# A change to a kernel

A Trainium2 kernel in raw Bass. Each change is traced through the code before it is run; then its result is given, and at the end why.

## The inputs

From the reference program:

~~~python
D_MODEL = 1024
BATCH = 1
SEQ = 256
DEPTH = 2
MIX_WIDTH = D_MODEL
GDN_HEADS = 4
GDN_HEAD_DIM = 128
GDN_WIDTH = GDN_HEADS * GDN_HEAD_DIM
GDN_CONV = 4
GDN_CHUNK = 64
NSA_HEADS = 8
NSA_KV_HEADS = 2
NSA_HEAD_DIM = 64
NSA_WIDTH = NSA_HEADS * NSA_HEAD_DIM
NSA_KV_WIDTH = NSA_KV_HEADS * NSA_HEAD_DIM
CMP_LEN = 32
CMP_STRIDE = 16
CMP_HIDDEN = 2 * NSA_HEAD_DIM
SEL_BLOCK = 64
N_SELECT = 16
WINDOW = 512
Q_BLOCK = 128
ROPE_THETA = 500000.0
ROT_DIM = NSA_HEAD_DIM // 4
D_FF = 2816
N_ADA = 9
NORM_EPS = 1e-6
IN_SIZES = (3 * GDN_WIDTH, GDN_WIDTH, GDN_HEADS, GDN_HEADS,
            NSA_WIDTH, NSA_KV_WIDTH, NSA_KV_WIDTH, NSA_KV_WIDTH,
            NSA_KV_WIDTH, NSA_KV_WIDTH, NSA_KV_WIDTH, 3 * NSA_HEADS)
IN_WIDTH = sum(IN_SIZES)
N_MIXERS = 2
N_META = 16
BLOCK = 128
EPS = 1e-6
NEG_INF = -1e30
FOX_HEADS = 16
FOX_HEAD_DIM = D_MODEL // FOX_HEADS
FOX_IN = 3 * D_MODEL + FOX_HEADS
FOX_FORGET_BIAS = 2.0
HG_HEADS = 8
HG_KEY_DIM = 128
N_GROUPS = 4
TOP_K = 2
def setup_inputs(seed=0):
    out = dict(first_inputs(seed))
    for name, value in second_inputs(seed + 1).items():
        if name != "x":
            out[name + "_2"] = value
    return out
def setup_inputs(seed=0):
    import zlib
    import numpy as np
    out = dict(_drawn_inputs(seed))
    spreads = {}
    factors = {'norm_g': 2.789,
     'gdn_norm_g': 5.031,
     'cmp_pe_k': 4.696,
     'nsa_norm_g': 4.081,
     'fox_norm_2': 3.613,
     'fox_b_f_2': 2.75,
     'fox_q_norm_2': 4.021,
     'fox_k_norm_2': 7.068,
     'hg_norm_2': 3.996,
     'hg_b_f_2': 64.0,
     'hg_lb_logits_2': 2.976,
     'hg_o_norm_2': 14.468,
     'moe_b_grp_2': 23.765,
     'moe_b_rt_2': 16.221,
     'moe_norm_2': 6.003}
    for name, (base, spread) in spreads.items():
        noise = np.random.default_rng([zlib.crc32(name.encode()), seed]).standard_normal(out[name].shape)
        drawn = base * np.exp(spread * noise) if base else spread * noise
        out[name] = jnp.asarray(drawn.astype(out[name].dtype))
    for name, factor in factors.items():
        out[name] = (out[name] * factor).astype(out[name].dtype)
    return out
~~~

## The kernel

This version passes the check below. Parts that the changes do not touch are left out, as marked.

~~~python
import itertools
from contextlib import ExitStack
import numpy as np
import concourse.bass as bass
from concourse import mybir
P = 128
D = 1024
KC = D // P
T1 = 256
META = 16
T2 = T1 + META
DEPTH = 2
NADA = 9 * D // P
GH = 4
# ... lines 15 to 25 left out
RING = 8
# ... lines 27 to 40 left out
    at, out = 0, {}
# ... lines 42 to 48 left out
VEC, NVEC = layout([("c", KC), ("ada_b", DEPTH * NADA), ("norm_g", DEPTH * 3 * KC), ("final_g", KC),
# ... lines 50 to 62 left out
FFN_SHARE = {(0, 0): (ADA_FIRST, 16), (0, 1): (32, 16), (1, 0): (48, 16), (1, 1): (68, 4)}
MIX_FIRST = (24, 28)
MIX_ADA = ((1, 1, 2, 2, 1, 1), (1, 1, 1, 1, 0, 0))
MIX_ORDER = (8, 9, 10, 11, 12, 13, 0, 1, 2, 3, 4, 5, 6, 7)
def ada_share(l, i, step):
    first, n = FFN_SHARE[l, i]
# ... lines 69 to 74 left out
def mix_share(l, p):
    first = MIX_FIRST[l] + sum(MIX_ADA[l][:p])
# ... lines 77 to 84 left out
    for st in stages:
# ... lines 86 to 137 left out
def releases(plan):
    count = dict(up_done=0, y_done=0, ada_rows=0, ada_acc=0, proj_done=0, xu=0, xd=0)
    out = []
    for s in plan:
# ... lines 142 to 151 left out
        elif s[0] == "edown":
            name, n = "xd", 1
            count[name] += 2 if s[2:4] == (1, 0) else 0
        elif s[0] == "hgin":
            out.append(("proj_done", count["proj_done"] + HG_LAST[s[1]]))
            count["proj_done"] += HG_LAST[-1] if s[1] == 15 else 0
# ... lines 158 to 163 left out
        else:
            name, n = "proj_done", slab_jobs(s)
        count[name] += n
# ... lines 167 to 173 stand in the diff
    out = []
    if st[0] == "mix":
        out += [("nq", c, c // 2, c % 2 * P, "act") for c in range(4)]
        out += [("nk", 0, 2, 0, "act"), ("vc", 0, 2, P, "act")]
        for i, slab in ((1, 3), (2, 4)):
# ... lines 179 to 182 left out
        out += qkv(0, 6) + qkv(2, 7) + [("cmp", c, 8 + c, 0, "act") for c in range(2)]
        out += [("gc", 0, 9, 0, "dve"), ("gr", 0, 9, 0, "dve"), ("gr", 1, 9, 0, "dve")]
        out += qkv(4, 10) + [("ct", 0, 10, 0, "act")] + qkv(6, 11) + [("cw", 0, 11, 0, "act")]
# ... lines 186 to 193 stand in the diff
            out += [("fv", (g, t), 3 * g + 2, 0, "act") for t in range(3)]
        out += [("half", c, 12 + c // 2, c % 2 * P, "dve") for c in range(KC)]
        out += [("out", c, 12 + c // 2, c % 2 * P, "dve") for c in range(KC)]
    elif st[0] == "hg":
        out += [("hq", c, c // 2, c % 2 * P, "act") for c in range(2 * KC)]
        value = lambda t: [("hv", (i, t), 8 + i, 0, "act") for i in range(4)]
        gate = lambda c0: [("hgate", c, 12 + c // 2, c % 2 * P, "act") for c in range(c0, c0 + 4)]
# ... lines 201 to 207 left out
    for st in stages:
# ... lines 209 to 215 left out
def x_written(stages):
    out, steps, jobs, dve_jobs, h = [("x_in", 32)], 0, 0, 0, 0
    for st in stages:
# ... lines 219 to 224 left out
        elif st[0] in ("mix", "fox", "hg"):
            dve_jobs += sum(j[4] == "dve" for j in stage_jobs(st))
            out.append(("proj_dve", dve_jobs))
# ... lines 228 to 344 left out
def build(nc, ap, stages, marks):
    plan = slab_plan(stages)
    free, arrive = releases(plan), arrivals(plan)
    with ExitStack() as ctx:
        sb = lambda name, shape, dt=F32: ctx.enter_context(nc.sbuf_tensor(name, shape, dt))
# ... lines 350 to 357 left out
        sq = sb("sq", [P, KC, T2])
# ... lines 359 to 365 left out
        ps = ctx.enter_context(nc.psum_tensor("ps", [P, 8, 512], F32))
        col = lambda name, i=0, n=1: vec[:, VEC[name][0] + i:VEC[name][0] + i + n]
        cst = lambda name, i=0, n=P: const[:, CONST[name][0] + i:CONST[name][0] + i + n]
        ident, ones, upper = cst("ident"), cst("ones"), cst("upper")
        eps = cst("eps", 0, 1)
        def view(at, *shape, whole=arena):
            n = int(np.prod(shape))
            v = whole[:, at:at + n]
            if len(shape) == 1:
                return v
            names = "abcd"[:len(shape)]
            return v.rearrange(f"p ({' '.join(names)}) -> p {' '.join(names)}", **dict(zip(names, shape)))
# ... lines 378 to 403 left out
        def _(sp):
            sp.dma_start(vec[:], ap["vec"]).then_inc(s["consts"], 16)
            sp.dma_start(const[:], ap["const"]).then_inc(s["consts"], 16)
            sp.dma_start(x[:, :, META:T2], ap["xT"].rearrange("p (k n) -> p k n", k=KC)).then_inc(s["x_in"], 16)
            sp.dma_start(x[:, :, 0:META], ap["metaT"].rearrange("p (k n) -> p k n", k=KC)).then_inc(s["x_in"], 16)
# ... lines 409 to 435 left out
            sp.dma_start(ap["outT"].rearrange("p (k n) -> p k n", k=KC), x[:, :, META:T2]).then_inc(s["out_done"], 16)
            sp.wait_ge(s["out_done"], 16)
        def stepper(engine, l=None, path="sparse"):
            eng = {"pe": nc.tensor, "act": nc.scalar, "dve": nc.vector}[engine]
            name = (lambda e: e + "_step") if l is None else (lambda e: f"{path}_{e}{l}")
            def mark(ins, *key):
                marks.put(name(engine), key)
                ins.then_inc(s[name(engine)], 1)
            def await_(other, *key):
                eng.wait_ge(s[name(other)], marks.value(name(other), key))
# ... lines 446 to 448 left out
        bank = lambda i, n=512: ps[:, i, 0:n]
        xs = lambda n: x[:, :, T2 - n:T2]
        QI, QO, ZS, NQK, VC, KC2, VT, SMALL = 0, 3108, 6180, 7204, 8996, 9252, 10276, 10788
# ... lines 452 to 455 left out
        VB, KBE, KD, DECT, LL, QE, TT, OT, NW, STATE, VN = (11300, 12324, 13348, 14372, 15396, 16420, 17444, 18468,
# ... lines 457 to 459 left out
        TT, OT, NW, STATE, VN = 11300, 12324, 13348, 13860, 7204
        ATT = DECT
# ... lines 462 to 486 left out
        before = lambda q, e: sum(j[4] == e for j in jobs[:job_at[q]])
# ... lines 488 to 554 left out
        def norm_of(st):
            if st[0] == "ffn" or st[0] == "mix":
                l, i = st[1], (1 if st[0] == "mix" else 2 * st[2])
                m = lambda j: (lambda k: mod[:, l, (3 * i + j) * KC + k:(3 * i + j) * KC + k + 1])
                return T1, m(1), m(0)
            name, at = {"final": ("final_g", 0), "fox": ("fox_g", 0), "hg": ("hg_g", 0)}.get(st[0], ("moe_g", None))
            at = KC * st[1] if at is None else at
            return (T1 if st[0] == "final" else T2), (lambda k: col(name, at + k)), None
        def gate_col(l, i, k):
            return mod[:, l, (3 * i + 2) * KC + k:(3 * i + 2) * KC + k + 1]
        def sum_slab(eng, steps, i, n):
# ... lines 566 to 568 left out
            wt = slab_view(i)
            for k in range(KC):
                if k == 0:
                    ins = nc.vector.tensor_scalar(acc[:, n % 4, :], wt[:, 0, :], cond[:, 0:1], None, ALU.mult)
                else:
                    ins = nc.vector.scalar_tensor_tensor(out=acc[:, n % 4, :], in0=wt[:, k, :], scalar=cond[:, k:k + 1],
# ... lines 575 to 581 left out
        def _(pe):
# ... lines 583 to 589 left out
            def run_jobs(q, st, lo, hi, slab, job, rhs=h, h_at=None, behind=False):
                n = T1 if st[0] == "mix" else T2
                seen = None
                for i, (kind, idx, sl, c0, _) in list(enumerate(stage_jobs(st)))[lo:hi]:
                    j = job + i
                    turns = 2 if kind in ("hv", "hgate", "fq", "fv") or (st[0], kind) == ("fox", "half") else 4
                    b = j % turns
                    if sl != seen:
                        if st[0] == "mix" and 3 <= sl < 6:
                            if sl == 3:
                                pe.wait_ge(s["ada_col"], shares_before(q))
# ... lines 601 to 607 stand in the diff
                        pe.wait_ge(s[job_read[j - back][0]], job_read[j - back][1])
                    wt = slab_view(nth_slab(st, slab, sl))
                    if kind == "cmp":
                        wt = slab_view(nth_slab(st, slab, sl), 16)
                        await_("dve", q, "kp", idx)
                        for i2 in range(16):
                            mm = nc.tensor.matmul(ps[0:32, b, 0:P], kp[:, idx, i2 // 8, i2 % 8], wt[:, i2, :], start=(i2 == 0), stop=(i2 == 15))
# ... lines 615 to 617 left out
                    elif (st[0], kind) == ("fox", "half"):
                        if idx == 0:
                            await_("act", q, "y_att", 3)
                        for k in range(4):
                            mm = nc.tensor.matmul(bank(b, n), wt[:, k, c0:c0 + P], rhs[:, k, 0:n], start=(k == 0),
                                                  stop=(k == 3))
                    elif st[0] == "hg" and kind in ("half", "out"):
                        span, o = ((0, HG_CUT), bank(4 + idx % 2, HG_CUT)) if kind == "half" else ((HG_CUT, T2), bank(b, P))
                        for k in range(KC):
                            if kind == "half" and i == lo and k == 0:
                                await_("dve", q, "y_hg", 0)
                            elif kind == "out" and i == lo and k % 4 == 0:
# ... lines 630 to 635 stand in the diff
                        if idx < 2:
                            await_("dve", q, "vb", idx)
                        for k in range(4, KC):
                            mm = nc.tensor.matmul(bank(4 + idx % 2, n), wt[:, k, c0:c0 + P], rhs[:, k, 0:n],
                                                  start=(k == 4), stop=(k == KC - 1))
                    elif kind in ("vtok", "gba", "fv", "hv"):
                        t = idx if kind == "gba" else idx[1]
                        at, size = (KT1 if st[0] == "mix" else KT2)[t]
                        width = {"vtok": P, "gba": 32}.get(kind, COLS)
                        if kind == "gba":
                            wt = ring[:, nth_slab(st, slab, sl) % RING, 0:KC * 32].rearrange("p (k n) -> p k n", k=KC)
                        for k in range(KC):
                            mm = nc.tensor.matmul(ps[0:size, b, 0:width], rhs[:, k, at:at + size],
                                                  wt[:, k, c0:c0 + width], start=(k == 0), stop=(k == KC - 1))
                    else:
                        ks = range(KC)
                        if kind == "out" and st[0] in ("mix", "fox"):
                            ks = range(4) if st[0] == "mix" else range(4, KC)
                        for k in ks:
                            if h_at and i == 0:
                                pe.wait_ge(s[h_at[0]], h_at[1] + k + 1)
                            mm = nc.tensor.matmul(bank(b, n), wt[:, k, c0:c0 + P], rhs[:, k, 0:n],
                                                  start=(k == ks[0]), stop=(k == ks[-1]))
                    mm.then_inc(s["proj_done"], 1)
                    if behind:
                        ss_behind(q + 1, idx)
            def pe_l2(q, l, idx, b):
                if idx % 2 == 0:
                    await_("act", q, "sq", idx // 2)
                for c in range(2):
                    mm = nc.tensor.matmul(ps[:, b, c * T1:(c + 1) * T1], ones, sq[:, 2 * idx + c, 0:T1], start=True, stop=True)
# ... lines 667 to 670 left out
            def pe_gr(q, l, t, b):
                for i in range(GH):
                    g1 = view(SMALL + 96, 8)[:, GH * t + i:GH * t + i + 1]
                    mm = nc.tensor.matmul(ps[:, b, i * P:(i + 1) * P], g1.to_broadcast([P, P]), upper, start=True, stop=True)
                return mm
            def pe_gk(q, l, t, b):
                await_("dve", q, "unitn", 3)
                for i in range(GH):
                    mm = nc.tensor.transpose(ps[:, b, i * P:(i + 1) * P], view(QO, 12, T1)[:, 4 + i, t * P:(t + 1) * P], ident)
                return mm
            def pe_kk(q, l, t, b):
                await_("dve", q, "unitn", 3)
                for i in range(GH):
# ... lines 684 to 691 left out
            def pe_cw(q, l, idx, b):
                hc = view(HC, 2, 32)
                await_("dve", q, "hc", 1)
                nc.tensor.matmul(ps[0:64, b, 0:32], col("w2k", l * 64, 64), hc[:, 0], start=True, stop=True)
                for e in range(2):
                    mm = nc.tensor.matmul(ps[0:NCMP, b, 64 + e * 64:128 + e * 64], hc[:, 1, e * 16:e * 16 + NCMP],
                                          col("w2v", l * 64, 64), start=True, stop=True)
                return mm
            def gdn_values(q):
                await_("act", q, "qkv", 2)
                for t in range(2):
                    for i in range(GH):
                        mm = nc.tensor.transpose(ps[:, 4 + t, i * P:(i + 1) * P],
# ... lines 705 to 710 stand in the diff
                uc, tc, pc = view(UC, 8, 32), view(TC, 8, 32), view(PC, 8, 32)
                eye = cst("near", 0, 32)
                def small(b, c, p):
                    return ps[c, b, 32 * p:32 * p + 32]
                for lev in range(5):
# ... lines 716 to 739 left out
                    if lev == 2:
                        turn_outputs(q, ("mix", l))
# ... lines 742 to 744 left out
                for p in range(8):
                    for c in (0, 64):
                        mm = nc.tensor.matmul(small(1, slice(c, c + 32), p), dd[c + 32:c + 64, p, c:c + 32],
# ... lines 748 to 750 left out
                for t in range(2):
                    for i in range(GH):
# ... lines 753 to 757 left out
                for p in range(8):
                    for c in (slice(0, 32), slice(64, 96)):
                        mm = nc.tensor.matmul(small(2, c, p), tc[c, p], pc[c, p], start=True, stop=True)
                mark(mm, q, "up", 5)
                for p in range(8):
                    mm = nc.tensor.matmul(small(3, slice(32, 64), p), pc[0:32, p], tc[0:32, p], start=True, stop=True)
# ... lines 764 to 778 left out
                nw, vn, st1, att, qe = view(NW, 4, P), hid_v, view(STATE, 4, P), view(ATT, 8, P), view(QE, 8, P)
                await_("dve", q, "u", 6)
                for i in range(GH):
                    mm = nc.tensor.matmul(ps[:, 1, i * P:(i + 1) * P], kbe[:, GH + i], uu[:, GH + i],
                                          start=True, stop=True)
                mark(mm, q, "w")
                for i in range(GH):
# ... lines 786 to 788 left out
                for i in range(GH):
# ... lines 790 to 793 left out
                await_("dve", q, "att", 0)
                for i in range(GH):
                    mm = nc.tensor.matmul(ps[:, 5, i * P:(i + 1) * P], vn[:, i], att[:, i], start=True, stop=True)
                mark(mm, q, "o", 0)
                await_("act", q, "nw")
                await_("act", q, "state")
                for i in range(GH):
# ... lines 801 to 817 stand in the diff
                    mm = nc.tensor.matmul(ps[:, 4 + j // 2, j % 2 * T1:j % 2 * T1 + T1], cst("rope"), nqk[:, j],
                                          start=True, stop=True)
                    if j % 2 or j == 6:
                        mark(mm, q, "rot", j // 2)
            def attention(q, st):
                units = attn_units(st)
                pb, pt = view(PB, 2, 2, T2), view(PT, 2, 2, 3 * P)
                def scores(n):
# ... lines 826 to 830 left out
                    if st[0] == "fox" and n % 6 == 0:
                        await_("dve", q, "fn", n // 6 * 4 + 3)
                    for e in range(2):
                        o = score_bank(st, n, e, keys)[0:qn]
                        fox = st[0] == "fox"
                        mm = nc.tensor.matmul(o, qt[64 * e:64 * e + 64, at:at + qn], kk[64 * e:64 * e + 64, 0:keys],
                                              start=True, stop=not fox)
                        if fox:
# ... lines 839 to 854 left out
                def values(n):
# ... lines 856 to 861 left out
                    if st[0] == "fox" and n % 6 == 0:
# ... lines 863 to 1054 left out
            def sparse_pe(q, l, slab):
# ... lines 1056 to 1058 left out
                def up_part(e, k):
# ... lines 1060 to 1065 left out
                    for c in range(4):
                        for hh in range(2):
                            wt = slab_view(slab + up_at(e, k, hh), 4)
# ... lines 1069 to 1078 left out
                def down_part(e):
# ... lines 1080 to 1082 left out
                    for hh in range(2):
                        if e:
                            slab_here(pe, slab + down_at(e, hh))
                            wt = slab_view(slab + down_at(e, hh), 2)
                        else:
                            pe.wait_ge(s["aside_in"], 32 * (l + 1))
                            wt = aside[hh]
# ... lines 1090 to 1094 left out
                        mm.then_inc(s["xd"], 1)
# ... lines 1096 to 1146 left out
            def dense_pe(q, l, slab):
                steps = 2 * NE
                mark2, await2 = stepper("pe", l, "dense")
                def up(k):
                    ex, hh = divmod(k, 2)
                    for f in range(2):
# ... lines 1153 to 1155 left out
                        for j, b in ((0, 0), (1, 2)):
                            for kk in range(2):
# ... lines 1158 to 1160 left out
                                wt = slab_view(i, 4)
# ... lines 1162 to 1169 left out
                def down(k):
                    ex, hh = divmod(k, 2)
                    i = slab + down_at(ex, hh)
                    wt = slab_view(i, 2) if ex else aside[hh]
# ... lines 1174 to 1178 left out
                    for d in range(KC):
# ... lines 1180 to 1184 left out
                        mm.then_inc(s[f"d_y{l}" if d < KC - 1 else "xd"], 1)
# ... lines 1186 to 1238 left out
            def ada_rows(i, n, b):
# ... lines 1240 to 1242 left out
                wt = slab_view(i)
# ... lines 1244 to 1300 left out
            for q, st in enumerate(stages):
# ... lines 1302 to 1318 left out
                n_ready += KC if st[0] == "mix" else 0
                if st[0] == "final":
                    continue
                if st[0] == "ffn":
                    n_ffn += 1
                    up_split(t, slab, n, first=(t == 0), h_at=KC * (n_ffn - 1))
# ... lines 1325 to 1336 left out
                elif st[0] == "mix":
                    job = job_at[q]
                    run_jobs(q, st, 0, 14, slab, job, h_at=("h_ready", n_ready - KC))
# ... lines 1340 to 1347 left out
                    run_jobs(q, st, 14, 16, slab, job)
                    await_("dve", q, "roped", 3)
                    scores(0)
                    for n_unit in range(n_units):
                        for i in MIX_STEPS[n_unit]:
                            run_jobs(q, st, i, i + 1, slab, job)
                        if n_unit == 15:
                            taken(pe, q, "cw", 0)
                        piece(n_unit)
# ... lines 1357 to 1364 stand in the diff
                    run_jobs(q, st, 0, 4, slab, job, h_at=("h_mul", n_mul - KC))
                    fox_logits(q)
                    for d in range(3):
                        run_jobs(q, st, 4 + d, 5 + d, slab, job)
# ... lines 1369 to 1371 left out
                    run_jobs(q, st, 7, 11, slab, job)
# ... lines 1373 to 1376 left out
                    for n_unit in range(n_units + 1):
                        piece(n_unit)
                        for what, i in fox_work(n_unit):
                            if what == "j":
                                run_jobs(q, st, i, i + 1, slab, job)
                            elif what == "h":
                                run_jobs(q, st, 28 + i, 29 + i, slab, job, rhs=view(FY, KC, T2))
# ... lines 1384 to 1390 left out
                    run_jobs(q, st, 36, 44, slab, job, rhs=view(FY, KC, T2), behind=True)
                    slab += 16
                elif st[0] == "hg":
                    job = job_at[q]
                    run_jobs(q, st, 0, 16, slab, job, h_at=("h_mul", n_mul - KC))
                    hg_scan(q, st, slab, job)
                    run_jobs(q, st, 44, 52, slab, job, behind=True)
# ... lines 1398 to 1402 left out
        def _(act):
# ... lines 1404 to 1419 left out
            def take(j):
                act.wait_ge(s["proj_done"], j + 1)
# ... lines 1422 to 1438 left out
            def mix_task(q, st, i):
# ... lines 1440 to 1443 left out
                if kind in ("qkv", "z"):
                    act.wait_ge(s["proj_done"], j + 1)
                    dst = view(QI, 12, T1 + 3)[:, idx, 3:] if kind == "qkv" else view(ZS, 4, T1)[:, idx]
                    nc.scalar.copy(dst, bank(b, T1)).then_inc(s["proj_act"], 1)
                elif kind == "cmp":
                    act.wait_ge(s["proj_done"], j + 1)
                    nc.scalar.copy(z30[0:32, idx], ps[0:32, b, 0:P]).then_inc(s["proj_act"], 1)
                elif kind == "ct":
                    act.wait_ge(s["proj_done"], j + 1)
                    mark(nc.scalar.activation(view(EC, 64), ps[:, b, 0:64], ACT.Exp, scale=-1.0), q, "ec")
                    nc.scalar.copy(view(ZC, 64), ps[:, b, 0:64]).then_inc(s["proj_act"], 1)
                elif kind == "cw":
                    act.wait_ge(s["proj_done"], j + 1)
# ... lines 1457 to 1459 left out
                elif kind == "gr":
                    act.wait_ge(s["proj_done"], j + 1)
                    mark(nc.scalar.activation(view(QE, 8, P)[:, 4 * idx:4 * idx + 4],
                                              ps[:, b, :].rearrange("p (a n) -> p a n", a=4), ACT.Exp), q, "eg", idx)
                elif kind == "l2":
                    act.wait_ge(s["proj_done"], j + 1)
# ... lines 1466 to 1470 left out
            def gdn_decays(q, t):
# ... lines 1472 to 1475 left out
                else:
                    mark(nc.scalar.activation(view(SMALL + 240, 8), view(SMALL + 224, 8), ACT.Exp), q, "ed")
                mark(nc.scalar.activation(dect[:, 4 * t:4 * t + 4], dect[:, 4 * t:4 * t + 4], ACT.Exp), q, "dect", t)
                mark(nc.scalar.activation(dd[:, 4 * t:4 * t + 4], dd[:, 4 * t:4 * t + 4], ACT.Exp, scale=-1.0), q, "dd", t)
            def gdn(q, l):
# ... lines 1481 to 1485 left out
                mark(nc.scalar.activation(view(ZS, 4, T1), view(ZS, 4, T1), ACT.Silu), q, "z")
                nc.scalar.preload_act_table_set("natural_log_exp_and_others")
                uu, uc, pc = view(UU, 8, P), view(UC, 8, 32), view(PC, 8, 32)
                for lev in range(1, 5):
# ... lines 1490 to 1495 left out
                    if lev == 2:
                        take_outputs(q, ("mix", l))
# ... lines 1498 to 1500 left out
                for c in (slice(0, 32), slice(64, 96)):
# ... lines 1502 to 1508 left out
                for c in (64, 0):
                    ins = nc.scalar.activation(uu[c:c + 32, :, c + 32:c + 64], eight(2, slice(c, c + 32)), ACT.Copy, scale=-1.0)
# ... lines 1511 to 1515 left out
                four = lambda b: ps[:, b, :].rearrange("p (a n) -> p a n", a=4)
                nw, vn, st1, ot = view(NW, 4, P), hid_v, view(STATE, 4, P), view(OT, 4, T1)
                await_("pe", q, "w")
                mark(nc.scalar.activation(nw, four(1), ACT.Copy, scale=-1.0), q, "nw")
                await_("pe", q, "vn", 0)
                mark(nc.scalar.copy(vn[:, 0:4], four(2)), q, "vn", 0)
# ... lines 1522 to 1540 stand in the diff
                act.wait_ge(s["proj_act"], act_before(q) + 6)
                for c, src in enumerate((nqk[:, 4], view(VC, T1))):
                    for g in range(2):
                        nc.scalar.copy(k2[0:64, c, g, :], src[64 * g:64 * g + 64, 0::2])
                        ins = nc.scalar.copy(k2[64:128, c, g, :], src[64 * g:64 * g + 64, 1::2])
                mark(ins, q, "kc2")
            def attention(q, st):
# ... lines 1548 to 1550 left out
                scale = 0.125 if st[0] == "mix" else 1.0
                def exp(n):
# ... lines 1553 to 1556 left out
                    for e in range(2):
                        ins = nc.scalar.activation(pb[0:qn, n % 2, e, 0:keys], pb[0:qn, n % 2, e, 0:keys], ACT.Exp,
                                                   bias=stat[0:qn, n % 4, 1, e:e + 1], scale=scale,
# ... lines 1560 to 1579 left out
            def nsa_root(q):
                for i in range(2):
                    r8 = nsa_rms[:, 8 * i:8 * i + 8]
                    await_("dve", q, "oss", i)
                    mark(nc.scalar.activation(r8, r8, ACT.Ln, scale=1.0 / 64, bias=eps), q, "orms0", i)
# ... lines 1585 to 1592 left out
            def square(q, d):
                act.wait_ge(s["proj_dve"], dve_before(q) + d + 1)
# ... lines 1595 to 1597 left out
            def root(q, d):
                await_("pe", q, "fss", d)
                mark(nc.scalar.activation(sq[:, d % 8, :], bank(7, T2), ACT.Ln, scale=1.0 / FOXD, bias=eps), q, "fln", d)
                await_("act", q, "fln", d)
                mark(nc.scalar.activation(sq[:, d % 8, :], sq[:, d % 8, :], ACT.Exp, scale=-0.5), q, "frn", d)
            def value_in(q, job, i):
                idx = stage_jobs(("fox",))[i][1]
                act.wait_ge(s["proj_done"], job + i + 1)
# ... lines 1606 to 1625 left out
            def hg_act(q, job, st):
# ... lines 1627 to 1630 left out
                def take(i):
                    kind, idx, _, _, _ = stage_jobs(st)[i]
                    act.wait_ge(s["proj_done"], job + i + 1)
# ... lines 1634 to 1720 left out
                for p in range(2):
                    await_("pe", q, "hon", 1 + p)
                    v = sq[:, 4 * p:4 * p + 4, HG_CUT:T2]
                    mark(nc.scalar.activation(v, ps[:, p, :].rearrange("p (a n) -> p a n", a=4), ACT.Ln, scale=1.0 / P,
                                              bias=eps), q, "hon0", 3 + p)
# ... lines 1726 to 1734 left out
            def sparse_act(q, l):
# ... lines 1736 to 1748 left out
                def take_y(e):
                    act.wait_ge(s["xd"], 2 * NE * l + 2 * e + 2)
# ... lines 1751 to 1782 left out
            def dense_act(q, l):
                steps = 2 * NE
                mark2, await2 = stepper("act", l, "dense")
                def gates(e):
                    w(f"gb_ps{l}", e + 1, 4)
                    nc.scalar.copy(view(GBC, 2, T2)[:, e % 2], bank(6, T2)).then_inc(s[f"gb_ready{l}"], 1)
                def step(k):
# ... lines 1790 to 1793 left out
                    for f in range(2):
# ... lines 1795 to 1801 left out
                        nc.scalar.activation(sil[:, f, 0:T2], bank(f, T2), ACT.Silu).then_inc(s[f"d_silu{l}"], 1)
# ... lines 1803 to 1822 left out
            def norm_root(q, n_norm, n):
# ... lines 1824 to 1831 left out
                nc.scalar.activation(rstd[:, 0:n], rstd[:, 0:n], ACT.Exp, scale=-0.5).then_inc(s["rstd_ready"], 1)
# ... lines 1833 to 1845 left out
            nc.scalar.activation(cond[:], col("c", 0, KC), ACT.Silu).then_inc(s["cond_ready"], 1)
# ... lines 1847 to 1850 left out
            for q, st in enumerate(stages):
# ... lines 1852 to 1860 left out
                n, scale, shift = norm_of(st)
# ... lines 1862 to 1886 left out
                elif st[0] == "mix":
                    job = job_at[q]
                    qi, zs, nqk = view(QI, 12, T1 + 3), view(ZS, 4, T1), view(NQK, 7, T1)
                    def evict(i):
# ... lines 1891 to 1893 left out
                        act.wait_ge(s["proj_done"], job + i + 1)
                        dst = {"qkv": lambda: qi[:, idx, 3:], "nq": lambda: nqk[:, idx], "z": lambda: zs[:, idx],
                               "nk": lambda: nqk[:, 4 + idx], "vc": lambda: view(VC, T1)}[kind]()
                        nc.scalar.copy(dst, bank((job + i) % 4, T1)).then_inc(s["proj_act"], 1)
# ... lines 1898 to 1902 left out
                    mark(nc.scalar.activation(view(SMALL + 128, 2, 28), view(SMALL, 2, 32)[:, :, 0:28], ACT.Exp,
                                              scale=-1.0), q, "sg")
# ... lines 1905 to 1954 left out
                elif st[0] == "hg":
# ... lines 1956 to 1959 left out
        def _(dve):
# ... lines 1961 to 1973 left out
            def conv(q, l, c):
                qi, qo = view(QI, 12, T1 + 3), view(QO, 12, T1)
                for tap in range(4):
                    tapw = col("conv", (4 * l + tap) * 12 + c)
# ... lines 1978 to 1993 left out
                mark(nc.vector.reciprocal(ec, ec), q, "ecr", c)
                await_("dve", q, "ecr", c)
                mark(nc.vector.tensor_tensor(view(HC, 2, 32)[:, c], zc, ec, ALU.mult), q, "hc", c)
# ... lines 1997 to 2003 stand in the diff
                                                             op0=ALU.mult, op1=ALU.add)
                    else:
                        ins = nc.vector.tensor_tensor(xd, src, xd, ALU.add)
                    ins.then_inc(s["proj_dve"], 1)
            def gdn_gates(q, l):
                ba, u8, sp, na = view(SMALL, 2, 32), view(SMALL + 184, 2, 4), view(SMALL + 192, 2, 4), view(SMALL + 204, 2, 4)
                dtb = col("dt", l * GH, GH).rearrange("p (a n) -> p a n", a=1).to_broadcast([P, 2, GH])
# ... lines 2011 to 2017 left out
                eab = view(SMALL + 200, 4).rearrange("p (a n) -> p a n", a=1).to_broadcast([P, 2, GH])
                mark(nc.vector.scalar_tensor_tensor(out=view(SMALL + 96, 2, 4), in0=sp, scalar=-1.0, in1=eab,
                                                    op0=ALU.mult, op1=ALU.mult), q, "g")
            def block_keys(q, l):
                await_("act", q, "kc2")
                for c, name in enumerate(("pek", "pev")):
                    for half in range(2):
                        pe8 = col(name, l * 16 + 8 * half, 8).rearrange("p (a b n) -> p a b n", a=1, b=1)
# ... lines 2026 to 2029 left out
            def gdn_decays(q, t, b):
# ... lines 2031 to 2034 left out
                for i in range(GH):
                    p = GH * t + i
# ... lines 2037 to 2040 left out
                nc.vector.tensor_tensor(gl[:, 4 * t:4 * t + 4], last, gc[:, 4 * t:4 * t + 4], ALU.subtract)\
                    .then_inc(s["proj_dve"], 1)
            def gdn_unit(q, b):
                await_("act", q, "rn", b)
                r, v = sq[:, 2 * b:2 * b + 2, 0:T1], view(QO, 12, T1)[:, 2 * b:2 * b + 2]
# ... lines 2046 to 2053 left out
            def gdn_keys(q, t, j):
# ... lines 2055 to 2064 left out
                dve.wait_ge(s["proj_done"], j + 1)
                nc.vector.tensor_tensor(view(KD, 8, P)[:, s4], src, along(SMALL + 240, t), ALU.mult)
                nc.vector.tensor_tensor(view(KBE, 8, P)[:, s4], src, along(SMALL + 256, t), ALU.mult)\
                    .then_inc(s["proj_dve"], 1)
# ... lines 2069 to 2073 left out
            def gdn_lower(q, t, j):
                dd = view(LL, 8, P)
                dve.wait_ge(s["proj_done"], j + 1)
# ... lines 2077 to 2082 left out
                ins.then_inc(s["proj_dve"], 1)
            def mix_task(q, st, i):
# ... lines 2085 to 2091 left out
                elif kind == "gc":
                    dve.wait_ge(s["proj_done"], j + 1)
                    nc.vector.tensor_copy(view(SMALL + 216, 8), ps[:, j % 4, 0:8]).then_inc(s["proj_dve"], 1)
# ... lines 2095 to 2108 left out
            def y_half(q, st, job, lo, hi):
                for c in range(lo, hi):
                    dve.wait_ge(s["proj_done"], job + 45 + c + 1)
                    xd = x[:, c, T2 - T1:T2]
                    nc.vector.scalar_tensor_tensor(out=xd, in0=bank(4 + c % 2, T1), scalar=gate_col(st[1], 1, c), in1=xd,
                                                   op0=ALU.mult, op1=ALU.add).then_inc(s["proj_dve"], 1)
            def gdn(q, l, job):
# ... lines 2116 to 2118 left out
                four = lambda b: ps[:, b, :].rearrange("p (a n) -> p a n", a=4)
# ... lines 2120 to 2177 left out
                for t in range(2):
                    s4 = slice(4 * t, 4 * t + 4)
                    await_("act", q, "dect", t)
                    mark(nc.vector.tensor_tensor(dect[:, s4], dect[:, s4], up4, ALU.mult), q, "dect", t)
                for t in range(2):
                    s4 = slice(4 * t, 4 * t + 4)
# ... lines 2184 to 2186 left out
                att = view(ATT, 8, P)
                for t in range(2):
                    s4 = slice(4 * t, 4 * t + 4)
                    await_("pe", q, "qk", t)
# ... lines 2191 to 2201 stand in the diff
                    m = 2 if b < 3 else 1
                    two = lambda t: t.rearrange("p (a n) -> p a n", a=1).to_broadcast([P, m, T1])
                    v = nqk[:, 2 * b:2 * b + m]
# ... lines 2205 to 2212 left out
            def attention(q, st):
                units = attn_units(st)
                pb, stat = view(PB, 2, 2, T2), view(STAT, 4, 3, 2)
                scale = 0.125 if st[0] == "mix" else 1.0
                fox = st[0] == "fox"
                oacc = view(OACC, 3, KC * P) if fox else nsa_out
                def softmax_max(n):
# ... lines 2220 to 2231 left out
                    if fox:
# ... lines 2233 to 2295 left out
            def fox_in(q, job, d):
                i = job + fox_job(d)
                dve.wait_ge(s["proj_done"], i + 1)
                nc.vector.tensor_copy(fox_chunk(d), bank(i % 2, T2)).then_inc(s["proj_dve"], 1)
            def fox_half(q, job, c):
                i = job + 28 + c
                dve.wait_ge(s["proj_done"], i + 1)
                nc.vector.tensor_tensor(x[:, c], bank(i % 2, T2), x[:, c], ALU.add).then_inc(s["proj_dve"], 1)
# ... lines 2304 to 2340 left out
            def hg_dve(q, job):
                def half_add(c):
                    dve.wait_ge(s["proj_done"], job + 36 + c + 1)
                    nc.vector.tensor_tensor(x[:, c, 0:HG_CUT], bank(4 + c % 2, HG_CUT), x[:, c, 0:HG_CUT], ALU.add)\
                        .then_inc(s["proj_dve"], 1)
# ... lines 2346 to 2528 left out
            def sparse_dve(q, l):
# ... lines 2530 to 2538 left out
                def take_turn(e):
                    await2("pe", "turn", e)
                    if e >= 2:
                        dve.wait_ge(s["xd"], 2 * NE * l + 2 * (e - 1))
# ... lines 2543 to 2584 left out
                mark(nc.vector.tensor_reduce(index, cand, X_AXIS, ALU.max), q, name + "idx")
                await_("dve", q, name + "idx")
                mark(nc.vector.tensor_tensor(onehot, rev, wide(index), ALU.is_equal), q, name + "oh")
            def route(q, l):
                lg, goh, el = view(LG, 3, 36), view(GOH, 3, GROUPS), view(EL, 3, PER_GROUP)
                top1, top2, el2 = view(TOP1, 3, PER_GROUP), view(TOP2, 3, PER_GROUP), view(EL2, 3, PER_GROUP)
                bias = col("moe_b", 36 * l, 36).rearrange("p (a n) -> p a n", a=1).to_broadcast([P, 3, 36])
# ... lines 2592 to 2621 left out
            def dense_dve(q, l):
# ... lines 2623 to 2641 left out
                def dense_add(k):
                    for d in range(KC):
# ... lines 2644 to 2649 left out
                        nc.vector.tensor_tensor(x[:, d], bank(4 + d % 2, T2), x[:, d], ALU.add).then_inc(s["moe_x"], 1)
# ... lines 2651 to 2702 left out
            def split_lo(i):
                dve.wait_ge(s["w_hi"], split_at[i] + 1)
                wt = slab_view(i)
# ... lines 2706 to 2726 left out
            def y_add(t, n, gate):
                for d in range(KC):
                    if d % 2 == 0:
                        dve.wait_ge(s["y_done"], KC * t + d + 2)
                    xd = x[:, d, T2 - n:T2]
# ... lines 2732 to 2734 left out
            def rope_tables():
                pos = arena[:, 0:T1].bitcast(I32)
                ang, turns, whole, r = (arena[:, T1 * i:T1 * (i + 1)] for i in range(1, 5))
# ... lines 2738 to 2760 left out
            for q, st in enumerate(stages):
# ... lines 2762 to 2766 left out
                n, scale, shift = norm_of(st)
# ... lines 2768 to 2812 left out
                elif st[0] in ("mix", "fox", "hg"):
                    job = job_at[q]
                    if st[0] == "mix":
                        l = st[1]
                        mark(nc.vector.memset(view(QI, 12, T1 + 3)[:, :, 0:3], 0.0), q, "pad")
                        for p in range(6):
                            for i, (kind, idx, sl, _, eng) in enumerate(stage_jobs(st)[:14]):
                                if eng == "dve" and sl == p:
                                    dve.wait_ge(s["proj_done"], job + i + 1)
# ... lines 2822 to 2826 left out
                                    ins.then_inc(s["proj_dve"], 1)
# ... lines 2828 to 2856 left out
                    elif st[0] == "hg":
                        hg_dve(q, job)
                    else:
                        mark(nc.vector.tensor_scalar(view(STAT + 40, 1), col("qg"), 0.125, None, ALU.mult), q, "qg")
# ... lines 2861 to 2875 left out
                        for n_unit in range(n_units):
# ... lines 2877 to 2880 left out
                            for what, i in fox_work(n_unit):
                                if what == "j" and stage_jobs(st)[i][0] == "fq":
                                    fox_in(q, job, i // 7 * 4 + i % 7)
                                elif what == "s":
                                    fox_norm(q, i)
                                elif what == "h":
# ... lines 2887 to 2893 stand in the diff
def kernel(**inputs):
    import concourse.bacc as bacc
    from concourse.bass_utils import run_bass_kernel_spmd
# ... lines 2897 to 2909 left out
~~~

## The check

Each version is built for the chip and then run in the instruction-level simulator with its race detector on. The run must end, and the outputs must be finite and agree with the reference within bounds. A version can fail by a data race, a semaphore race, a deadlock, NaN or inf, wrong values, a read of memory that it has not written, or a refusal by the build. The simulator fills memory that was never written with NaN and refuses most reads of bytes that still belong to an earlier tile.

## Change 1, to the kernel above

~~~diff
--- before.py
+++ after.py
@@ -167,7 +167,7 @@
         out.append((name, count[name]))
     return out
 def slab_jobs(s):
-    return {"mixin": (2, 2, 3, 3, 2, 2, 6, 6, 2, 2, 2, 3, 3, 2), "cmpw": (1, 4), "mixout": (10, 2, 2, 2), "foxout": (10, 2, 2, 2), "hgout": (10, 2, 2, 2),
+    return {"mixin": (2, 2, 3, 3, 2, 2, 6, 6, 2, 2, 2, 3, 3, 2), "cmpw": (1, 4), "mixout": (18, 2, 2, 2), "foxout": (10, 2, 2, 2), "hgout": (10, 2, 2, 2),
             "foxin": (2,) * 8 + (3,) * 4,
             "hgin": (2,) * 8 + (3,) * 4 + (2,) * 4}.get(s[0], (2,) * 4)[s[-2]]
 def stage_jobs(st):
@@ -186,8 +186,7 @@
         out += qkv(8, 12) + qkv(10, 13)
         out += [("l2", 0, 14, 0, "act"), ("l2", 1, 14, 0, "act"), z(0), ("l2", 2, 14, 0, "act"), ("l2", 3, 14, 0, "act"), z(1)]
         out += [z(2), ("gk", 0, 15, 0, "dve"), ("gk", 1, 15, 0, "dve"), z(3), ("kk", 0, 15, 0, "dve"), ("kk", 1, 15, 0, "dve")]
-        out += [("half", c, 16 + c // 2, c % 2 * P, "dve") for c in range(KC)]
-        out += [("out", c, 16 + c // 2, c % 2 * P, "dve") for c in range(KC)]
+        out += [(kind, c, 16 + c // 2, c % 2 * P, "dve") for kind in ("half", "first", "out") for c in range(KC)]
     elif st[0] == "fox":
         for g in range(4):
             out += [("fq", KC * part + 2 * g + c, 3 * g + part, c * P, "dve") for part in range(2) for c in range(2)]
@@ -601,7 +600,7 @@
                             mix_cols(q, st, sl - 3 and sum(MIX_ADA[st[1]][:sl - 2]), sum(MIX_ADA[st[1]][:sl - 1]))
                         slab_here(pe, nth_slab(st, slab, sl))
                         seen = sl
-                    back = 2 if kind == "half" else turns
+                    back = 2 if kind == "half" or (st[0], kind) == ("mix", "first") else turns
                     if (st[0], kind) == ("fox", "out") and idx == 0:
                         back = 1
                     if j >= back:
@@ -630,6 +629,13 @@
                                 await_("dve", q, "y_hg", 1 + k // 4)
                             mm = nc.tensor.matmul(o, wt[:, k, c0:c0 + P], rhs[:, k, span[0]:span[1]], start=(k == 0),
                                                   stop=(k == KC - 1))
+                    elif st[0] == "mix" and kind in ("first", "out"):
+                        at, o = (0, ps[:, (7, 2)[idx % 2], 0:P]) if kind == "first" else (P, bank(b, P))
+                        if idx == 0:
+                            await_("dve", q, "y_gdn", at // P)
+                            await_("dve", q, "att", 1)
+                        for k in range(4):
+                            mm = nc.tensor.matmul(o, wt[:, k, c0:c0 + P], rhs[:, k, at:at + P], start=(k == 0), stop=(k == 3))
                     elif kind == "half":
                         if idx == 0:
                             await_("act", q, "y_att", 1)
@@ -705,6 +711,12 @@
                                                  view(QO, 12, T1)[:, 8 + i, t * P:(t + 1) * P], ident)
                     mark(mm, q, "vtok", t)
             def gdn(q, l, st, slab, job):
+                def root_sums(t):
+                    await_("act", q, "osq", t)
+                    for c in range(GH):
+                        mm = nc.tensor.matmul(ps[:, t, c * P:(c + 1) * P], ones, sq[:, c, t * P:(t + 1) * P], start=True,
+                                              stop=True)
+                    mark(mm, q, "on", t)
                 qo = view(QO, 12, T1)
                 half = lambda a, b: run_jobs(q, st, 45 + a, 45 + b, slab, job)
                 dd, tri, uu = view(LL, 8, P), view(TT, 8, P), view(UU, 8, P)
@@ -801,17 +813,16 @@
                     nc.tensor.matmul(ps[:, 3, i * P:(i + 1) * P], uu[:, GH + i], vb[:, GH + i], start=True, stop=False)
                     mm = nc.tensor.matmul(ps[:, 3, i * P:(i + 1) * P], nw[:, i], st1[:, i], start=False, stop=True)
                 mark(mm, q, "vn", 1)
+                root_sums(0)
                 await_("act", q, "vn", 1)
                 await_("dve", q, "att", 1)
                 for i in range(GH):
                     nc.tensor.matmul(ps[:, 6, i * P:(i + 1) * P], vn[:, GH + i], att[:, GH + i], start=True, stop=False)
                     mm = nc.tensor.matmul(ps[:, 6, i * P:(i + 1) * P], st1[:, i], qe[:, GH + i], start=False, stop=True)
                 mark(mm, q, "o", 1)
-                await_("act", q, "osq")
-                for c in range(GH):
-                    mm = nc.tensor.matmul(ps[:, c // 2, c % 2 * T1:c % 2 * T1 + T1], ones, sq[:, c, 0:T1],
-                                          start=True, stop=True)
-                mark(mm, q, "on")
+                run_jobs(q, st, 53, 56, slab, job)
+                root_sums(1)
+                run_jobs(q, st, 56, 61, slab, job)
             def nsa_rope(q, l):
                 nqk = view(NQK, 7, T1)
                 for j in range(7):
@@ -1357,8 +1368,7 @@
                     piece(n_units)
                     await_("dve", q, "o", n_units - 1)
                     gdn(q, st[1], st, slab, job)
-                    await_("dve", q, "y_gdn")
-                    run_jobs(q, st, 53, 61, slab, job, behind=True)
+                    run_jobs(q, st, 61, 69, slab, job, behind=True)
                     slab += 20
                 elif st[0] == "fox":
                     job = job_at[q]
@@ -1522,19 +1532,21 @@
                 await_("pe", q, "state")
                 mark(nc.scalar.copy(st1, four(4)), q, "state")
                 await_("pe", q, "o", 0)
+                mark(nc.scalar.activation(sq[:, 0:4, 0:P], four(5), ACT.Square), q, "osq", 0)
                 mark(nc.scalar.copy(ot[:, :, 0:P], four(5)), q, "ot", 0)
                 await_("pe", q, "vn", 1)
                 mark(nc.scalar.copy(vn[:, 4:8], four(3)), q, "vn", 1)
+                def root(t):
+                    v = sq[:, 0:4, t * P:(t + 1) * P]
+                    await_("pe", q, "on", t)
+                    mark(nc.scalar.activation(v, four(t), ACT.Ln, scale=1.0 / P, bias=eps), q, "on0", t)
+                    await_("act", q, "on0", t)
+                    mark(nc.scalar.activation(v, v, ACT.Exp, scale=-0.5), q, "on", t)
+                root(0)
                 await_("pe", q, "o", 1)
+                mark(nc.scalar.activation(sq[:, 0:4, P:T1], four(6), ACT.Square), q, "osq", 1)
                 mark(nc.scalar.copy(ot[:, :, P:T1], four(6)), q, "ot", 1)
-                await_("act", q, "ot", 1)
-                mark(nc.scalar.activation(sq[:, 0:4, 0:T1], ot, ACT.Square), q, "osq")
-                await_("pe", q, "on")
-                for b in range(2):
-                    mark(nc.scalar.activation(sq[:, 2 * b:2 * b + 2, 0:T1], ps[:, b, :].rearrange("p (a n) -> p a n", a=2),
-                                              ACT.Ln, scale=1.0 / P, bias=eps), q, "on0", b)
-                await_("act", q, "on0", 1)
-                mark(nc.scalar.activation(sq[:, 0:4, 0:T1], sq[:, 0:4, 0:T1], ACT.Exp, scale=-0.5), q, "on")
+                root(1)
             def nsa_blocks(q, l, job):
                 nqk = view(NQK, 7, T1)
                 await_("dve", q, "roped", 2)
@@ -1997,7 +2009,7 @@
             def y_out(q, st, job, first, n):
                 for c in range(KC):
                     dve.wait_ge(s["proj_done"], job + first + c + 1)
-                    n = P if st[0] == "hg" else n
+                    n = P if st[0] in ("hg", "mix") else n
                     src, xd = bank((job + first + c) % 4, n), x[:, c, T2 - n:T2]
                     if st[0] == "mix":
                         ins = nc.vector.scalar_tensor_tensor(out=xd, in0=src, scalar=gate_col(st[1], 1, c), in1=xd,
@@ -2191,11 +2203,20 @@
                     await_("dve", q, "dect", t)
                     mark(nc.vector.tensor_tensor(att[:, s4], dect[:, s4], four(6 + t), ALU.mult), q, "att", t)
                 ot = view(OT, 4, T1)
-                await_("act", q, "on")
-                mark(nc.vector.scalar_tensor_tensor(out=ot, in0=ot, scalar=col("gdn_g", l), in1=sq[:, 0:4, 0:T1],
-                                                    op0=ALU.mult, op1=ALU.mult), q, "on")
-                await_("dve", q, "on")
-                mark(nc.vector.tensor_tensor(h[:, 0:4, 0:T1], ot, view(ZS, 4, T1), ALU.mult), q, "y_gdn")
+                for t in range(2):
+                    ts = slice(t * P, (t + 1) * P)
+                    await_("act", q, "on", t)
+                    await_("act", q, "ot", t)
+                    mark(nc.vector.scalar_tensor_tensor(out=ot[:, :, ts], in0=ot[:, :, ts], scalar=col("gdn_g", l),
+                                                        in1=sq[:, 0:4, ts], op0=ALU.mult, op1=ALU.mult), q, "on", t)
+                    await_("dve", q, "on", t)
+                    mark(nc.vector.tensor_tensor(h[:, 0:4, ts], ot[:, :, ts], view(ZS, 4, T1)[:, :, ts], ALU.mult),
+                         q, "y_gdn", t)
+                    for c in {0: range(3), 1: range(3, KC)}[t]:
+                        dve.wait_ge(s["proj_done"], job + 53 + c + 1)
+                        xd = x[:, c, META:META + P]
+                        nc.vector.scalar_tensor_tensor(out=xd, in0=ps[:, (7, 2)[c % 2], 0:P], scalar=gate_col(l, 1, c), in1=xd,
+                                                       op0=ALU.mult, op1=ALU.add).then_inc(s["proj_dve"], 1)
             def nsa_rope(q, l):
                 nqk, tmp = view(NQK, 7, T1), view(RTMP, 2, T1)
                 for b in range(4):
@@ -2887,7 +2908,7 @@
                                     fox_half(q, job, i)
                         output(n_units - 1)
                         fox_half(q, job, 7)
-                    first = {"mix": 53, "fox": 36, "hg": 44}[st[0]]
+                    first = {"mix": 61, "fox": 36, "hg": 44}[st[0]]
                     for i in split_seq(q + 1, stages[q + 1])[0:2]:
                         split_lo(i)
                     y_out(q, st, job, first, n)
~~~

### Trace

1. Hunks in order.
 - `slab_jobs`: "mixout" entry 0 goes from 10 to 18.
 - `stage_jobs`: mix gains eight "first" jobs. Half is 45..52, first 53..60, out 61..68, on slabs 16..19.
 - `run_jobs` wait: `back` is 2 for ("mix","first").
 - `run_jobs` matmul: first writes `ps[:, (7, 2)[idx % 2], 0:P]`; out writes `bank(b, P)` from columns P..2P of h.
 - PE `gdn`: `root_sums(t)` writes bank t; the jobs are run in parts 53..55 and 56..60.
 - PE main loop: the wait on "y_gdn" leaves, and 61..68 run.
 - ACT: "osq", "on0" and "on" are split by t, and Square reads banks 5 and 6.
 - DVE: `y_out` n becomes P; the norm is split by t, with "first" additions into x; `first` becomes 61.

2. Slab release. Slab 16 serves all halves, all firsts, and out 0 and 1 before it is finished: 8 + 8 + 2 = 18. Slabs 17, 18 and 19 add 2 each, and 45 + 24 = 69 jobs result. The counts agree.

3. Coverage of x. META is 16, so first updates columns 16..143, and out with n = P updates T2-P..T2, which is 144..271. The two are disjoint and complete. Each half still covers all of T1 from k = 4..7, and first/out use k = 0..3 for their own token half. The sums are right.

4. Could PE, ACT and DVE wait in a ring? PE marks "o",0, then "vn",1, and then `root_sums(0)` waits for ACT "osq",0, which needs only "o",0. ACT copies vn 1, then `root(0)` waits for "on",0. PE then waits for "vn",1 and marks "o",1. Jobs 53..55 need DVE "y_gdn",0, which needs ACT "on",0 and "ot",0; first 2 waits for the read of first 0, which DVE performs in t = 0 (`range(3)`). `root_sums(1)` waits for "osq",1, which needs "o",1. First 3, 4 and 5 wait for first 1, 2 and 3; first 3 is read after "y_gdn",1, whose inputs come from `root_sums(1)`, already issued. The ring does not exist in the printed lines.

5. Moved reads and removed waits.
 - Square used to read `ot` behind `await_("act", q, "ot", 1)`; it now reads bank 5 or 6 behind `await_("pe", q, "o", t)`.
 - ot is read by DVE behind `await_("act", q, "ot", t)`.
 - sq columns ts are written by Square, then Ln, then Exp; `on0` separates the last two, and PE's "on" mark orders the Square's sq bytes.
 - The removed "y_gdn" wait is replaced by the indexed one at idx 0.
 - Scalar activation on PSUM into SBUF is legal, as is a vector op with one PSUM tensor input. The second tensor input, xd, is in SBUF.

6. Banks entered by first. Bank 7 held the qk product read by `four(6 + t)` for t = 1; `await_("dve", q, "att", 1)` at idx 0 closes that. Bank 2 held vn 0; ACT reads it before it marks "vn",1, and PE has waited for "vn",1. Neither first write is exposed to the older contents.
 Banks 0 and 1 for `root_sums`: bank 1 was w, read at "nw", which PE awaited. The last reader of bank 0 is in left-out lines.

7. Within first: idx c and c + 2 share a bank, and back = 2 waits for `job_read[j - 2]`. First 2 waits for first 0, and first 7 waits for first 5. First 0 and 1 wait for half 6 and 7, harmlessly. This rotation is sound.

8. Now the hand-over from first to out. Question: can an out job enter bank 2 while first 7 is unread there? Out uses `b = j % turns` with turns 4, so bank 2 is in its rotation, and `back = turns` waits for `job_read[j - 4]`. Out c therefore waits for first c + 4 when c < 4. First 7, the last tenant of bank 2, is waited for only by out 3.

9. Which out hits bank 2? `(job + 61 + c) % 4 == 2`. The first mix stage, if its job_at is 0, gives c = 1: (62) % 4 = 2. The second mix stage begins 69 later, since `before` sums over one global `jobs` list; then 69 + 61 = 130, 130 % 4 = 2, c = 0. The exact start of job_at is in left-out lines, but 69 % 4 = 1, so if the second mix stage follows the first with no other job-bearing stage between, the two residues differ. The safe case needs job % 4 == 2, which cannot hold for both stages.

10. Run the second stage by hand with job 69. First 7 is j = 129: it waits for first 5, writes bank 2 and increments proj_done. Out 0 is j = 130: it waits for `job_read[126]`, which is first 4, already awaited by first 6. Its other waits are for slab 16, "y_gdn",1 and "att",1. On DVE, "y_gdn",1 is marked before the loop `range(3, KC)` that reads first 3..7, so it says nothing about first 7. Slab 16 is still resident. Out 0 with `start=True` then overwrites `ps[:, 2, 0:P]`.
 DVE's reader of that range waits for proj_done of first 7 and only then reads `ps[:, 2, 0:P]`; no semaphore leads from this read to out 0.

11. Could another ordering save it? `ss_behind(q + 1, idx)` runs after an out's matmul, so it cannot hold out 0. For out 1 in the first stage it might wait, but its body is left out. The PE queue orders these PE writes among themselves, not against DVE reads. The Trainium skill's PSUM page says engine accesses to one bank and quadrant must be kept apart by semaphore, since the hardware does not arbitrate; here both touch the same bytes of all four quadrants.

12. The other out banks. Bank 1 was read by ACT before "on",1, which "y_gdn",1 implies; bank 0 likewise. Bank 3 was read at "vn",1, awaited by PE. Bank 7 is never used by out. Only bank 2 is open.

13. Weighing. The arithmetic, waits and operands hold, and no ring of waits appears. The unordered pair is PE's out write into bank 2 against DVE's read of first 7, with `back = 4` reaching one job too far back in each exposed stage. The out follows first 7 immediately on PE while DVE still has to finish it, and nothing orders the two, so the detector should meet it. Wrong values for chunk 7 would be the later consequence. The forecast is a data race on PSUM bank 2.

Verdict before the run: it fails with a data race (chance of passing: 6 in 100).

### Result

The version failed with a data race.

~~~text
PsumBankConflict: PSUM bank conflict (core 0): DVE READ(ps) and the earlier PE WRITE(ps) both use PSUM bank 2, partitions 0-31, and nothing orders them: the earlier instruction is PE instruction #2829 and engine DVE is only synchronized with PE instructions through #2821.
Prior Instruction I-4452 :  PE Matmult out=[dt.float32@ps_set+1024:[[4096, 128], [1, 128]]] in=[dt.float32@h_set+944:[[2176, 128], [1, 128]], dt.float32@ring_set+2944:[[16384, 128], [1, 128]]] start_tensor_calc=False stop_tensor_calc=True tile_size=(128, 128) tile_position=(0, 0)  update:S[proj_done]++1
Current Instruction I-26311 : DVE TensorScalarPtr wait:S[proj_done]>=61 out=[dt.float32@x_set+1920:[[2176, 128], [1, 128]]] in=[dt.float32@ps_set+1024:[[4096, 128], [1, 128]], dt.float32@arena_set+23223:[[23320, 128], [1, 1]], dt.float32@x_set+1920:[[2176, 128], [1, 128]]] op0=AluOpType.mult reverse0=False op1=AluOpType.add reverse1=False apply_transpose=False is_tensor_scalar_addr=False is_scalar_tensor_tensor=True is_tensor_tensor_scan=False negate_second_output=False  update:S[proj_dve]++1
~~~

## Trying a fix

Steps 8 and 9 found it: DVE's `proj_done` >= 61 is first 7 with job 0. PE's write, h offset 944 = 3*272 + 128, is out 1, j = 62, in bank 2; it waited only for `job_read[58]`. Out 0 must wait for first 7's read.

~~~diff
--- before.py
+++ after.py
@@ -602,5 +602,5 @@
                         seen = sl
                     back = 2 if kind == "half" or (st[0], kind) == ("mix", "first") else turns
-                    if (st[0], kind) == ("fox", "out") and idx == 0:
+                    if st[0] in ("mix", "fox") and kind == "out" and idx == 0:
                         back = 1
                     if j >= back:
~~~

Out 0 now waits for `job_read[j - 1]`, the read of first 7. DVE reads the firsts in order, so all their reads in banks 7 and 2 precede every out, whichever out gets bank 2. DVE needs only "y_gdn",1 and the first jobs for that read, so no ring forms. No count or space changes. The remaining risk is an earlier reader of bank 0, or the sums behind the outs, in left-out lines. Chance of passing: 88 in 100.

The patched version passed the check.

The run confirms that with `back = 1` at out 0 the reported pair is ordered; the patched version was not run on a chip. It cures the fault. In the first stage out 0 enters bank 1, so its overlap with DVE's read of first 7 is given up needlessly; a wait at the out with `b == 2` would do. So "Out 0 must wait for first 7's read" is too strong for that stage, where out 1 must. That `job_read` holds the semaphore and count of each job's reader rests on left-out lines.

## Why change 1 failed

The rule is in the message and on the Trainium skill's PSUM page: accesses by two engines to one bank and quadrant must be ordered. Before the change the outs followed halves in banks 4 and 5, outside their own rotation over banks 0 to 3. A chip could be harmed (not run), because the hardware does not arbitrate and out 1 can overwrite bytes still to be read.

The trace in hindsight. Steps 8 and 9 decided it: the four-job wait against a two-bank rotation, and c = 1 for job 0, the pair reported.

False:
- Step 2, "Slab 16 serves all halves, all firsts": by `16 + c // 2` it serves halves, firsts and outs 0 and 1; 18 is the cumulative job count.
- Step 13, "one job too far back": out 1 waits for job 58 and needs 60, two short; out 0 in step 10 waits for 126 and needs 129, three short.
- Step 13, "follows first 7 immediately": out 0's four matmuls come between in the reported stage.

Step 11's doubt about the left-out `ss_behind` is settled: it did not order the reported pair. Step 10's second stage rests on left-out starts, and the message does not report it; the patched version's wait at out 0 covers it whatever the residue.

To carry over. When a new group of jobs gets its own PSUM banks, check for the next group's jobs that enter those banks whether their waits, the look-back wait or another, cover the bank's last reader, computing the job number modulo the rotation for each stage.
